# A change to a kernel

A Trainium2 kernel in raw Bass. Each change is traced through the code before it is run; then its result is given, and at the end why.

## The inputs

From the reference program:

~~~python
D_MODEL = 1024
BATCH = 1
SEQ = 1024
DEPTH = 1
DEC_BATCH = 8
DEC_SEQ = 4
PAST_LEN = 4096
PAGE_SIZE = 128
D_MIX = D_MODEL
HG_WIDTH = D_MIX // 2
HG_HEADS = 4
HG_DK = HG_WIDTH // HG_HEADS
HG_DV = HG_DK
HG_CHUNK = 64
NSA_WIDTH = D_MIX - HG_WIDTH
NSA_HEADS = 8
NSA_DK = NSA_WIDTH // NSA_HEADS
NSA_KV_HEADS = 2
NSA_GROUP = NSA_HEADS // NSA_KV_HEADS
CMP_STRIDE = 16
CMP_BLOCK = 32
CMP_PARTS = CMP_BLOCK // CMP_STRIDE
CMP_HIDDEN = 4 * NSA_DK
SLC_BLOCK = 64
SLC_TOPK = 16
WINDOW = 512
WIN_QBLOCK = 128
SLC_QBLOCK = 16
N_KV_SLOTS = 4
D_FF = 2816
CONV_W = 3
EPS = 1e-6
COL_KV = N_KV_SLOTS * NSA_KV_HEADS * NSA_DK
COL_WIN = 2 * NSA_KV_HEADS * NSA_DK
COL_GATE = 3 * NSA_HEADS
SPLITS = (HG_WIDTH, HG_WIDTH, HG_WIDTH, HG_WIDTH, NSA_WIDTH, COL_KV, COL_WIN, COL_GATE)
D_IN = 4 * HG_WIDTH + NSA_WIDTH + COL_KV + COL_WIN + COL_GATE
kernel_name = "hgrn2_nsa_convffn_hybrid_step"
_drawn_inputs = setup_inputs
def setup_inputs(seed: int = 0) -> dict:
    key = jax.random.key(seed)
    ks = jax.random.split(key, 24)
    f32 = jnp.float32
    nrm = lambda k, shape, scale=1.0: scale * jax.random.normal(k, shape, f32)
    n_pages = PAST_LEN // PAGE_SIZE
    n_used = DEC_BATCH * n_pages
    n_pool = n_used + n_used // 4
    win_len = min(WINDOW, PAST_LEN)
    page_table = jax.random.permutation(ks[3], n_pool)[:n_used].reshape(DEC_BATCH, n_pages).astype(jnp.int32)
    return {
        "x_prompt": nrm(ks[0], (BATCH, SEQ, D_MODEL)),
        "x_sample": nrm(ks[1], (DEC_BATCH, DEC_SEQ, D_MODEL)),
        "cache_nsa_kv": nrm(ks[2], (DEPTH, n_pool, PAGE_SIZE, N_KV_SLOTS, NSA_KV_HEADS, NSA_DK)),
        "cache_win_kv": nrm(ks[4], (DEPTH, DEC_BATCH, win_len, 2, NSA_KV_HEADS, NSA_DK)),
        "state_hgrn": nrm(ks[5], (DEPTH, DEC_BATCH, HG_HEADS, HG_DK, HG_DV), 0.3),
        "state_ffn_conv": nrm(ks[6], (DEPTH, DEC_BATCH, CONV_W - 1, D_FF)),
        "page_table": page_table,
        "norm1": 1.0 + nrm(ks[7], (DEPTH, D_MODEL), 0.05),
        "w_in": nrm(ks[8], (DEPTH, D_MODEL, D_IN), D_MODEL ** -0.5),
        "hg_lb_logits": nrm(ks[9], (DEPTH + 1, HG_WIDTH)),
        "hg_norm": 1.0 + nrm(ks[10], (DEPTH, HG_WIDTH), 0.05),
        "cmp_pe": nrm(ks[11], (DEPTH, 2, CMP_PARTS, CMP_STRIDE, NSA_DK), 0.5),
        "cmp_w1": nrm(ks[12], (DEPTH, 2, CMP_PARTS, CMP_STRIDE, NSA_DK, CMP_HIDDEN), (CMP_BLOCK * NSA_DK) ** -0.5),
        "cmp_w2": nrm(ks[13], (DEPTH, 2, CMP_HIDDEN, NSA_DK), CMP_HIDDEN ** -0.5),
        "w_out": nrm(ks[14], (DEPTH, D_MIX, D_MODEL), D_MIX ** -0.5),
        "norm2": 1.0 + nrm(ks[15], (DEPTH, D_MODEL), 0.05),
        "w_gate": nrm(ks[16], (DEPTH, D_MODEL, D_FF), D_MODEL ** -0.5),
        "w_val": nrm(ks[17], (DEPTH, D_MODEL, D_FF), D_MODEL ** -0.5),
        "conv_w": nrm(ks[18], (DEPTH, CONV_W, D_FF), CONV_W ** -0.5),
        "conv_b": nrm(ks[19], (DEPTH, D_FF), 0.02),
        "w_down": nrm(ks[20], (DEPTH, D_FF, D_MODEL), D_FF ** -0.5),
        "norm_f": 1.0 + nrm(ks[21], (D_MODEL,), 0.05),
    }
def setup_inputs(seed=0):
    import zlib
    import numpy as np
    out = dict(_drawn_inputs(seed))
    spreads = {}
    factors = {'conv_b': 5.743}
    for name, (base, spread) in spreads.items():
        noise = np.random.default_rng([zlib.crc32(name.encode()), seed]).standard_normal(out[name].shape)
        drawn = base * np.exp(spread * noise) if base else spread * noise
        out[name] = jnp.asarray(drawn.astype(out[name].dtype))
    for name, factor in factors.items():
        out[name] = (out[name] * factor).astype(out[name].dtype)
    return out
~~~

## The kernel

This version passes the check below. Parts that the changes do not touch are left out, as marked.

~~~python
from contextlib import ExitStack
import concourse.bass as bass
from concourse import mybir
F32 = mybir.dt.float32
F32R = mybir.dt.float32r
I32 = mybir.dt.int32
U32 = mybir.dt.uint32
ALU = mybir.AluOpType
ACT = mybir.ActivationFunctionType
AX = mybir.AxisListType
P = 128
D = 1024
KD = D // P
T = 1024
DB, DS = 8, 4
DT = DB * DS
TOK = T + DT
NT = T // P + 1
# ... lines 19 to 26 left out
FF = 2816
# ... lines 28 to 36 left out
    def __init__(self, eng, sem, base=0):
        self.eng, self.sem, self.base, self.n = eng, sem, base, 0
# ... lines 39 to 48 left out
    at = np.arange(P + DT)
# ... lines 50 to 56 left out
    row = np.arange(P)
# ... lines 58 to 70 left out
def project_in(nc, io, keep, scratch, consts_sb):
    qh, fg, qn = keep["qh"], keep["fg"], keep["qn"]
    ident = consts_sb["ident"]
# ... lines 74 to 78 left out
    LW = D_IN - 6 * HGW
# ... lines 80 to 91 left out
    with ExitStack() as ctx:
        sb = lambda name, shape, dt=F32: ctx.enter_context(nc.sbuf_tensor(name, shape, dt))
        sem = lambda name: ctx.enter_context(nc.semaphore(name))
        with ExitStack() as place:
            kk = place.enter_context(nc.sbuf_tensor("kk", [P, HH, TOK], F32))
# ... lines 97 to 112 left out
        two = lambda name, shape: ctx.enter_context(nc.sbuf_tensor(name, shape, F32R))
        xH, xL = two("xH", [P, KD, TOK]), two("xL", [P, KD, TOK])
        raw = sb("raw1", [P, KD, LW])
# ... lines 116 to 118 left out
        bank = [ctx.enter_context(nc.psum_tensor(f"pj{i}", [P, 512], F32)) for i in range(8)]
# ... lines 120 to 128 left out
        xH_ready, wH_ready, wL_ready = sem("p1_xH_ready"), sem("p1_wH_ready"), sem("p1_wL_ready")
# ... lines 130 to 134 left out
        sig_ready, f_ready, logf_ready, a_ready = sem("p1_sig_ready"), sem("p1_f_ready"), sem("p1_logf_ready"), sem("p1_a_ready")
# ... lines 136 to 139 left out
        def evacuate(eng, u, kind, g, a, n0, nw, copy, gate=None):
# ... lines 141 to 173 left out
        def _(sp):
# ... lines 175 to 186 left out
            flat = io["page_table"].rearrange("b (h p) -> (b h) p", h=2)
# ... lines 188 to 220 left out
        def _(act):
# ... lines 222 to 231 left out
            def high(t, h):
# ... lines 233 to 262 left out
            def queries(h):
                nc.scalar.activation(qh[:, h, :], qh[:, h, :], ACT.Silu).then_inc(sig_ready, 1)
# ... lines 265 to 277 left out
        def _(dve):
# ... lines 279 to 313 left out
            step = Steps(dve, lb_step)
# ... lines 315 to 324 left out
            step = Steps(dve, idx_step)
# ... lines 326 to 388 left out
def prompt_attention(nc, io, keep, scratch, consts_sb):
    ident = consts_sb["ident"]
# ... lines 391 to 396 left out
    AHEAD = 2
# ... lines 398 to 419 left out
    NU = len(units)
# ... lines 421 to 430 left out
    def merged(i):
        back = units[i].groups if 0 <= i < NU else 0
        front = units[i + AHEAD].fills if i + AHEAD < NU else 0
# ... lines 434 to 440 left out
    with ExitStack() as ctx:
        sb = lambda name, shape, dt=F32: ctx.enter_context(nc.sbuf_tensor("a4_" + name, shape, dt))
        sem = lambda name: ctx.enter_context(nc.semaphore("p4_" + name))
        vv, kk, qs = keep["vv"], keep["kk"], keep["qs"]
        KT = [keep["KTa"], sb("KTb", [P, 2, 2, T], F32R)]
        Q = [keep["Qa"], sb("Qb", [P, R, T], F32R)]
# ... lines 447 to 466 left out
        s_ready, max_ready, e_ready, c_ready, p_ready = (sem(n) for n in ("s_ready", "max_ready", "e_ready", "c_ready", "p_ready"))
        cs_step, cs_ready, ce_ready, cd_step, cc_ready, cp_ready = (sem(n) for n in (
            "cs_step", "cs_ready", "ce_ready", "cd_step", "cc_ready", "cp_ready"))
        t_ready, h_ready, l_ready, pv_ready = (sem(n) for n in ("t_ready", "h_ready", "l_ready", "pv_ready"))
# ... lines 471 to 523 left out
        def _(act):
# ... lines 525 to 569 left out
            for i in range(-AHEAD, NU + 1):
                turned = 0
# ... lines 572 to 591 left out
        def _(dve):
# ... lines 593 to 660 left out
            for i in range(-AHEAD, NU + 1):
                order = merged(i)
                turned = 0
# ... lines 664 to 680 left out
        def _(pe):
            for e in range(4):
                if e == 3:
                    pe.wait_ge(kL_ready, 1)
                for b in range(4):
                    keys = kk[:, e // 2, 4 * (e % 2) + b].rearrange("p d x -> p (d x)")
# ... lines 687 to 776 left out
def project_out(nc, io, keep, scratch, consts_sb):
    ident, hH, hL = consts_sb["ident"], keep["hH"], keep["hL"]
    with ExitStack() as ctx:
        sb = lambda name, shape: ctx.enter_context(nc.sbuf_tensor("a5_" + name, shape, F32))
        sem = lambda name: ctx.enter_context(nc.semaphore("p5_" + name))
# ... lines 782 to 790 left out
        to = [ctx.enter_context(nc.psum_tensor(f"to{i}", [P, 4, P], F32)) for i in range(2)]
        py = [ctx.enter_context(nc.psum_tensor(f"py{i}", [P, 512], F32)) for i in range(4)]
        th = [ctx.enter_context(nc.psum_tensor(f"th{i}", [P, 4, P], F32)) for i in range(2)]
        soft = consts_sb["soft"]
        w_front_in, w_back_in = soft["p5_w_in0"], [sem(f"w_back_in{i}") for i in range(4)]
        wH_ready, wL_ready, oL_ready = sem("wH_ready"), sem("wL_ready"), sem("oL_ready")
        g2_in, x1_out = sem("g2_in"), [soft["p5_x1_out0"], soft["p5_x1_out1"]]
# ... lines 798 to 800 left out
                             "xs_ready", "hT_ready", "hT_kept"))
# ... lines 802 to 807 stand in the diff
        @block.sync
        def _(sp):
            sp.dma_start(g2[:], io["norm2"].rearrange("a (k p) -> p (a k)", p=P), allow_slow_non_contiguous=True).then_inc(g2_in, 16)
            for t in range(NT):
# ... lines 812 to 818 left out
                else:
# ... lines 820 to 825 stand in the diff
                r = rows_of(t)
                pool.wait_ge(rs_ready, 1)
                pool.wait_ge(o_in[t % 3], arrived(t))
                x = o[0:r, t % 3, 0:HGW].rearrange("p (h v) -> p h v", h=HH)
# ... lines 830 to 843 stand in the diff
        def _(act):
            act.wait_ge(var_ready, 1)
            nc.scalar.activation(rs[:], rs[:], ACT.Sqrt).then_inc(dev_ready, 1)
            for k in range(KD):
# ... lines 848 to 851 left out
                nc.scalar.copy(wH5[:, k], w5[k // 4][:, k % 4]).then_inc(wH_ready, 1)
            def high_of_o(t):
                r = rows_of(t)
                for h in range(2):
                    turned = h == 0 or t == NT - 1
# ... lines 857 to 862 left out
                    nc.scalar.copy(oH[:, t % 2, 4 * h:4 * h + 4, 0:r], to[h][:, :, 0:r] if turned else o_T(t)).then_inc(oT_kept, 1)
            high_of_o(0)
            for t in range(NT):
# ... lines 866 to 870 left out
                    act.wait_ge(ss_ready, t)
# ... lines 872 to 877 stand in the diff
            dve.wait_ge(dev_ready, 1)
            nc.vector.reciprocal(rs[:], rs[:]).then_inc(rs_ready, 1)
            for k in range(KD):
                dve.wait_ge(wH_ready, k + 1)
                nc.vector.tensor_tensor(wL5[:, k], w5[k // 4][:, k % 4], wH5[:, k].bitcast(F32), ALU.subtract).then_inc(wL_ready, 1)
            dve.wait_ge(g2_in, 16)
            def rest_of_o(t):
                r = rows_of(t)
                for h in range(2):
                    dve.wait_ge(oT_kept, 2 * t + h + 1)
                    nc.vector.tensor_tensor(oL[:, t % 2, 4 * h:4 * h + 4, 0:r], to[h][:, :, 0:r] if h == 0 or t == NT - 1 else o_T(t),
                                            oH[:, t % 2, 4 * h:4 * h + 4, 0:r].bitcast(F32), ALU.subtract).then_inc(oL_ready, 1)
# ... lines 890 to 929 left out
        def _(pe):
# ... lines 931 to 939 left out
            def turn_h(t):
                r = rows_of(t)
                pe.wait_ge(xs_ready, t + 1)
                for h in range(2):
                    if t >= 1:
                        pe.wait_ge(hT_kept, 2 * (t - 1) + h + 1)
# ... lines 946 to 954 stand in the diff
                for h in range(2):
                    if t >= 2:
                        pe.wait_ge(x1_ready, 2 * (t - 2) + h + 1)
                    for k in range(KD):
                        if t == 0 and h == 0:
                            pe.wait_ge(wL_ready, k + 1)
# ... lines 961 to 967 left out
def feed_forward(nc, io, keep, scratch, consts_sb):
    ident, yt, yc, small_tail = consts_sb["ident"], keep["yt"], keep["yc"], keep["tail_tok"]
    wdH, wdL, wraw, aH, aL = keep["wdH"], keep["wdL"], keep["wraw"], keep["aH"], keep["aL"]
    hH, hL = keep["hH"], keep["hL"]
    NF = FF // P
# ... lines 973 to 979 left out
    with ExitStack() as ctx:
        sb = lambda name, shape: ctx.enter_context(nc.sbuf_tensor("a6_" + name, shape, F32))
        sem = lambda name: ctx.enter_context(nc.semaphore("p6_" + name))
        aT = sb("aT", [P, NF, TOK])
# ... lines 984 to 1003 stand in the diff
        row_in = [sem(f"row_in{i}") for i in range(3)]
        y_out = [sem(f"y_out{i}") for i in range(3)]
        (nf_in, d_ready, y_ready, ss_ready, ms_ready, root_ready, out_step, out_ready, t_ready, t_kept, t_out) = (
            sem(n) for n in ("nf_in", "d_ready", "y_ready", "ss_ready", "ms_ready", "root_ready", "out_step", "out_ready",
                             "t_ready", "t_kept", "t_out"))
# ... lines 1009 to 1012 left out
        sample = lambda u, s: u[:, 2 + T:].rearrange("p (b t) -> p b t", b=DB)[:, :, s:s + DS]
        def finish(t):
# ... lines 1015 to 1022 left out
            dve.wait_ge(out_step, t + 1)
# ... lines 1024 to 1037 stand in the diff
                if t >= 3:
                    sp.wait_ge(y_out[t % 3], 16 * (t // 3))
# ... lines 1040 to 1046 stand in the diff
                    sp.wait_ge(wdL_ready, n - NS_W + 1)
                sp.dma_start(wraw[:, n % NS_W], w[:, 2 * g:2 * g + 2, c * QW:(c + 1) * QW]).then_inc(wd_in[n % NS_W], 16)
# ... lines 1049 to 1062 left out
        def _(pool):
# ... lines 1064 to 1068 left out
            pool.wait_ge(v_ready, NF + 2)
            for i in range(3):
                residual_in(i)
            pool.wait_ge(a_ready, NF + 1)
            pool.dma_start(normf, io["norm_f"].rearrange("(a n) -> a n", a=1).to_broadcast([P, D])).then_inc(nf_in, 16)
            for i in range(3 * NT):
# ... lines 1075 to 1080 left out
                    pool.dma_start(io["cv_s"][0].rearrange("b t f -> (b t) f"), small_tail[2:18, :]).then_inc(t_out, 16)
                if 1 <= i and i + 2 < 3 * NT:
# ... lines 1083 to 1090 stand in the diff
                nc.scalar.copy(wH[:, a].rearrange("p k n -> p (k n)"), raw[:, a].rearrange("p k n -> p (k n)")).then_inc(wH_ready, 1)
            def gate_tile(f, j, more):
                if more:
                    high_part(f + 1, 0)
                act.wait_ge(u_ready, f + 3)
                act.wait_ge(a_ready, f + 1)
# ... lines 1097 to 1099 left out
                nc.scalar.copy(sample(U[j], 2), bank[2][:, 320:352].rearrange("p (b t) -> p b t", b=DB)).then_inc(u_kept, 1)
                act.wait_ge(c_ready, f + 1)
                nc.scalar.activation(C[:], C[:], ACT.Gelu_apprx_tanh).then_inc(g_ready, 1)
# ... lines 1103 to 1111 left out
            def high_w(c, g):
                n = NGR * c + g
                if c >= 1 and g < NGR - 1:
                    act.wait_ge(w_used, (NGR - 1) * (c - 1) + g + 1)
# ... lines 1116 to 1118 left out
                nc.scalar.copy(wdH[:, 2 * g:2 * g + 2, :], wraw[:, n % NS_W]).then_inc(wdH_ready, 1)
# ... lines 1120 to 1137 left out
            act.wait_ge(v_ready, NF + 2)
            high_w(0, 0)
            act.wait_ge(a_ready, NFH + 1)
# ... lines 1141 to 1143 left out
            act.wait_ge(a_ready, NF + 1)
# ... lines 1145 to 1166 left out
                    squares(t - 1)
# ... lines 1168 to 1182 stand in the diff
            def product_tile(f, j, more):
                at = bass.ds(f, 1)
                if more:
                    rest(f + 1, 0)
                step = Steps(dve, c_step, 6 * f)
                u = U[j]
                nc.vector.tensor_copy(cwj[:, j, :], cw[:, at, :].rearrange("p o t -> p (o t)"))
                step(nc.vector.tensor_copy(sample(u, 0)[:, :, 0:2], pastT[:, at, :].rearrange("p o (b t) -> p (o b) t", b=DB)))
                dve.wait_ge(u_kept, f + 1)
                wj = lambda k: cwj[:, j, k:k + 1]
                c_p, c_s = C[:, 0:T], C[:, T:TOK].rearrange("p (b t) -> p b t", b=DB)
                step(nc.vector.tensor_scalar(c_p, prompt(u, 0), wj(0), wj(3), ALU.mult, ALU.add))
                step(nc.vector.tensor_scalar(c_s, sample(u, 0), wj(0), wj(3), ALU.mult, ALU.add))
                step(nc.vector.scalar_tensor_tensor(c_p, prompt(u, 1), wj(1), c_p, ALU.mult, ALU.add))
                step(nc.vector.scalar_tensor_tensor(c_s, sample(u, 1), wj(1), c_s, ALU.mult, ALU.add))
                nc.vector.scalar_tensor_tensor(c_p, prompt(u, 2), wj(2), c_p, ALU.mult, ALU.add)
                nc.vector.scalar_tensor_tensor(c_s, sample(u, 2), wj(2), c_s, ALU.mult, ALU.add).then_inc(c_ready, 1)
# ... lines 1200 to 1202 left out
                dve.wait_ge(g_ready, f + 2)
                dve.wait_ge(v_ready, f + 3)
# ... lines 1205 to 1207 left out
                last.then_inc(a_ready, 1)
                assert step.n == 6
                dve.wait_ge(a_ready, f + 2)
# ... lines 1211 to 1230 left out
            def add(i):
# ... lines 1232 to 1240 left out
                nc.vector.tensor_tensor(dst, dst, bank[t % 3][0:r, 0:QW], ALU.add).then_inc(y_ready, 1)
# ... lines 1242 to 1268 left out
            add(LASTD - 1)
# ... lines 1270 to 1283 stand in the diff
            with pe.Fori(0, NF // 2) as i:
                for j in range(2):
# ... lines 1286 to 1292 stand in the diff
                            for k in range(KD):
                                for part, (wp, hp) in enumerate(((wH, hH), (wH, hL), (wL, hH))):
                                    last = nc.tensor.matmul(bank[3 * a + n][:, 0:w], wp[:, a, k, :], hp[:, k, c0:c0 + w],
                                                            start=(k + part == 0), stop=(k == KD - 1 and part == 2))
                        last.then_inc((u_ready, v_ready)[a], 1)
            for i in range(LASTD):
# ... lines 1299 to 1302 left out
                for f in range(NF):
# ... lines 1304 to 1315 left out
                    elif t == NT - 1 and f % 2 == 1:
                        last.then_inc(w_used, 1)
                if i < 6:
# ... lines 1319 to 1322 left out
                    last.then_inc(t_ready, 1)
# ... lines 1324 to 1328 left out
def select(nc, io, keep, scratch, consts_sb):
    ident = consts_sb["ident"]
    z = scratch["z_tok"]
    NS = 8
# ... lines 1333 to 1335 left out
    with ExitStack() as ctx:
        sb = lambda name, shape, dt=F32: ctx.enter_context(nc.sbuf_tensor("a5_" + name, shape, dt))
        sem = lambda name: ctx.enter_context(nc.semaphore("p7_" + name))
# ... lines 1339 to 1350 left out
        qblk = sb("qblk", [P, DB, 32])
# ... lines 1352 to 1374 left out
        vv, kk, KT, Q, V2, qs = keep["vv"], keep["kk"], keep["KTa"], keep["Qa"], keep["V2a"], keep["qs"]
# ... lines 1376 to 1385 left out
        small_in, vn_in, q_in, setup = (sem(n) for n in (
# ... lines 1387 to 1389 left out
        q_ready, kn_ready, kn_kept, sig_ready, g_ready, g_step, g_kept = (sem(n) for n in (
# ... lines 1391 to 1393 left out
        c_step, c_max, c_exp, c_done, pc_turned, pc_step, pc_kept, imp_ready, k_step, sel_ready, exp_ready = (sem(n) for n in (
# ... lines 1395 to 1481 left out
        def _(act):
# ... lines 1483 to 1509 left out
            def turned(G):
# ... lines 1511 to 1521 left out
            def keys_high(e):
                act.wait_ge(kT_ready, e + 1)
                nc.scalar.mul(KT[:, 0, e // 2, 512 * (e % 2):512 * (e % 2) + 512], tr[e % 2][:], SCALE).then_inc(kH_ready, 1)
# ... lines 1525 to 1548 left out
        def _(dve):
# ... lines 1550 to 1585 left out
            def normalize(G):
                dve.wait_ge(c_exp, G + 1)
                cs(nc.vector.reciprocal(col[:, G, 1:2], col[:, G, 1:2]))
                nc.vector.tensor_scalar(Pc[:, 0:NCD - 1], Pc[:, 0:NCD - 1], col[:, G, 1:2], None, ALU.mult).then_inc(c_done, 1)
# ... lines 1590 to 1619 left out
            def turned(G):
# ... lines 1621 to 1701 left out
        def _(pe):
# ... lines 1703 to 1781 left out
            def turn_keys(e):
# ... lines 1783 to 1786 left out
                for b in range(4):
                    keys = kk[:, e // 2, 4 * (e % 2) + b].rearrange("p d x -> p (d x)")
# ... lines 1789 to 1833 left out
def compress_and_scan(nc, io, keep, scratch, consts_sb):
    ident = consts_sb["ident"]
    kcT_p, vc_p = keep["kcT_p"], keep["vc_p"]
    z = scratch["z_tok"]
    NS = 8
    NU = DB + 1
# ... lines 1840 to 1844 left out
    with ExitStack() as ctx:
        sb = lambda name, shape, dt=F32: ctx.enter_context(nc.sbuf_tensor("a3_" + name, shape, dt))
        sem = lambda name: ctx.enter_context(nc.semaphore("p3_" + name))
        w1L = sb("w1L", W1_SHAPE, F32R)
        w1 = keep["w1"]
# ... lines 1850 to 1856 stand in the diff
        brow = sb("brow", [2, 512])
# ... lines 1858 to 1860 left out
        qblk = sb("qblk", [P, DB, 32])
# ... lines 1862 to 1887 left out
        st = ctx.enter_context(nc.psum_tensor("cst", [P, 512], F32))
        w_in, q_in = sem("w_in"), sem("q_in")
        x_in = [consts_sb["soft"][f"p3_x_in{i}"] for i in range(3)]
        row_ready, row_kept, bias_ready, bias_kept, q_ready = (sem(n) for n in ("row_ready", "row_kept", "bias_ready", "bias_kept", "q_ready"))
        xt_clear = sem("xt_clear")
# ... lines 1893 to 1898 stand in the diff
        rows_kept, rows_turned = sem("rows_kept"), sem("rows_turned")
# ... lines 1900 to 1918 left out
        def turned(X2, u, s, k, g, a):
# ... lines 1920 to 1924 left out
        PAIRS = NS * DB
# ... lines 1926 to 1935 left out
        def bank(at, kind):
            return pt[(3 * at + kind) % 2]
# ... lines 1938 to 1957 left out
        def _(pool):
# ... lines 1959 to 1978 left out
            def scaled(n):
# ... lines 1980 to 1982 left out
                step = Steps(pool, sc_step, n)
# ... lines 1984 to 2097 left out
        def _(act):
            flat = lambda x, s: x[:, :, :, s].rearrange("p k q h -> p (k q) h")
# ... lines 2100 to 2116 left out
            def hidden(u, k):
                act.wait_ge(mm_ready, 2 * (NS * u + NS - 1) + k + 1)
                if u == 0:
                    act.wait_ge(bias_kept, 1)
                else:
                    act.wait_ge(c_ready, 2 * (u - 1) + k + 1)
                if u == DB:
                    nc.scalar.copy(prow[:, k, :], ph[2 * k][:, 0:256]).then_inc(rows_kept, 1)
# ... lines 2125 to 2135 left out
            def keep_scores(n):
                act.wait_ge(s_ready, 4 * (n + 1))
                if n >= 2:
                    act.wait_ge(s_out2[n % 2], 16 * (n // 2))
                nc.scalar.copy(sx[:, n % 2, :], st[:]).then_inc(s_kept, 1)
            def high_parts(at, k):
                u, s = at // NS, at % NS
                act.wait_ge(t_ready[k], at + 1)
                if at >= 2:
                    act.wait_ge(mm_ready, 2 * (at - 2) + k + 1)
# ... lines 2146 to 2157 stand in the diff
                u, s = at // NS, at % NS
# ... lines 2159 to 2162 left out
                for k in range(2):
                    if at + 1 < LAST:
# ... lines 2165 to 2170 stand in the diff
                    squares(at // 2)
# ... lines 2172 to 2174 left out
        def _(dve):
            flat = lambda x, s: x[:, :, :, s].rearrange("p k q h -> p (k q) h")
# ... lines 2177 to 2230 left out
            def keep_blocks(u):
                dve.wait_ge(c_ready, 2 * u + 2)
                if u == DB:
                    nc.vector.tensor_scalar(kcT_p[:], st[0:DK, 0:P].rearrange("p (g n) -> p g n", g=NG)[:, :, 0:NCP - 1], SCALE, None, ALU.mult)
                    nc.vector.tensor_copy(vc_p[0:NCP - 1].rearrange("p g d -> p (g d)"), st[0:NCP - 1, 256:384]).then_inc(c_kept, 1)
# ... lines 2236 to 2238 left out
                nc.vector.tensor_copy(kvc[:, u % 2, :], st[:]).then_inc(c_kept, 1)
            def low_parts(at, k):
                u, s = at // NS, at % NS
                for g in range(NG):
                    dve.wait_ge(h_ready, 8 * at + 4 * k + 2 * g + 2)
                    for a in range(2):
                        hi = turned(XTH, u, s, k, g, a)
                        last = nc.vector.tensor_tensor(turned(XTL, u, s, k, g, a), split(bank(at, k)[:], u, k, g, a), hi.bitcast(F32), ALU.subtract)
                last.then_inc(l_ready, 1)
# ... lines 2248 to 2257 stand in the diff
                dve.wait_ge(w1H_ready, s + 1)
                nc.vector.tensor_tensor(flat(w1L, s), flat(w1, s), flat(w1H, s).bitcast(F32), ALU.subtract).then_inc(w1L_ready, 1)
# ... lines 2260 to 2265 stand in the diff
            for k in range(2):
                low_parts(0, k)
            keys(0)
            dve.wait_ge(row_ready, 1)
            nc.vector.tensor_copy(brow[:, 0:256], hg[0:2, 0:256])
            nc.vector.tensor_copy(brow[:, 256:512], st[0:2, 0:256]).then_inc(row_kept, 1)
            dve.wait_ge(q_in, 32)
            for g in range(NG):
# ... lines 2274 to 2279 stand in the diff
            weigh(0)
            for at in range(LAST):
                u, s = at // NS, at % NS
# ... lines 2283 to 2286 left out
                    keep_blocks(u - 1)
# ... lines 2288 to 2293 stand in the diff
                        results(n)
# ... lines 2295 to 2304 left out
        def _(pe):
            def turn(at, kind):
# ... lines 2307 to 2321 left out
                last.then_inc(t_ready[kind], 1)
# ... lines 2323 to 2338 left out
            def turn_prompt(k):
                pe.wait_ge(rows_kept, k + 1)
                for m in range(2):
                    last = nc.tensor.transpose(ph[2 * k + 1][:, P * m:P * m + P], prow[:, k, P * m:P * m + P], ident[:])
                last.then_inc(rows_turned, 1)
            def score(at):
                u, s = at // NS, at % NS
                if u == DB:
# ... lines 2347 to 2359 stand in the diff
                if u == 0:
# ... lines 2361 to 2369 left out
                last.then_inc(c_ready, 1)
# ... lines 2371 to 2377 left out
                last.then_inc(c_ready, 1)
# ... lines 2379 to 2472 left out
def hybrid_step(nc, io):
    with ExitStack() as ctx:
        sb = lambda name, shape: ctx.enter_context(nc.sbuf_tensor(name, shape, F32))
# ... lines 2476 to 2487 left out
        consts = {"ident": sb("ident", [P, P]), "in": ctx.enter_context(nc.semaphore("ident_in"))}
        with nc.Block() as block:
            @block.sync
            def _(sp):
                sp.dma_start(consts["ident"][:], io["c_ident"]).then_inc(consts["in"], 16)
# ... lines 2493 to 2499 stand in the diff
            keep["kcT_p"] = mid.enter_context(nc.sbuf_tensor("kcT_p", [DK, NG, NCP - 1], F32))
# ... lines 2501 to 2503 left out
            with ExitStack() as later:
# ... lines 2505 to 2538 left out
        with ExitStack() as high:
            at = lambda stack, name, shape, dt=F32: stack.enter_context(nc.sbuf_tensor(name, shape, dt))
            with ExitStack() as later:
# ... lines 2542 to 2547 left out
                with ExitStack() as tail:
                    keep["tail_tok"] = at(tail, "tail_tok", [2 * DB + 2, FF])
                keep["yt"] = at(later, "yt", [P, 3, D])
            keep["hH"] = at(high, "hH", [P, KD, TOK], F32R)
# ... lines 2552 to 2561 stand in the diff
            feed_forward(nc, io, keep, scratch, consts)
_INS = ["x_prompt", "x_sample", "cache_nsa_kv", "cache_win_kv", "state_hgrn", "state_ffn_conv", "page_table", "norm1", "w_in",
        "hg_lb_logits", "hg_norm", "cmp_pe", "cmp_w1", "cmp_w2", "w_out", "norm2", "w_gate", "w_val", "conv_w", "conv_b",
# ... lines 2565 to 2574 left out
    arrays, io = {}, {}
# ... lines 2576 to 2578 left out
        io[name] = nc.dram_tensor(f"in_{name}", a.shape, _mybir.dt.from_np(a.dtype), kind="ExternalInput").ap()
    for name, a in shape_constants().items():
        arrays[name] = a
        io[name] = nc.dram_tensor(name, a.shape, _mybir.dt.from_np(a.dtype), kind="ExternalInput").ap()
    for name, shape in _OUTS.items():
        io[name] = nc.dram_tensor(f"out_{name}", shape, _mybir.dt.float32, kind="ExternalOutput").ap()
# ... lines 2585 to 2587 left out
~~~

## The check

Each version is built for the chip and then run in the instruction-level simulator with its race detector on. The run must end, and the outputs must be finite and agree with the reference within bounds. A version can fail by a data race, a semaphore race, a deadlock, NaN or inf, wrong values, a read of memory that it has not written, or a refusal by the build. The simulator fills memory that was never written with NaN and refuses most reads of bytes that still belong to an earlier tile.

## Change 1, to the kernel above

~~~diff
--- before.py
+++ after.py
@@ -802,6 +802,9 @@
         hH_ready = sem("hH_ready")
         var_ready, dev_ready, rs_ready, scaled = (sem(n) for n in ("var_ready", "dev_ready", "rs_ready", "scaled"))
         rs = keep["hg_ss"]
+        NF = FF // P
+        conv = keep["conv_rows"]
+        conv_in, conv_turned, conv_kept = sem("conv_in"), sem("conv_turned"), sem("conv_kept")
         block = ctx.enter_context(nc.Block())
         arrived = lambda t: 48 * (t // 3 + 1) - (16 if t == NT - 1 else 0)
         o_T = lambda t: o[:, t % 3, HGW:D].rearrange("p (k c) -> p k c", k=4)
@@ -820,6 +823,13 @@
                     sp.dma_start(o[0:r, t % 3, :], scratch["o_mix"][t * P:t * P + r, :]).then_inc(o_in[t % 3], 16)
                 src = io["x_prompt"][0, t * P:(t + 1) * P, :] if t < NT - 1 else io["x_sample"].rearrange("b t d -> (b t) d")
                 sp.dma_start(x[0:r, t % 3, :], src).then_inc(o_in[t % 3], 16)
+                if t == 2:
+                    sp.dma_start(conv[0:3, :], io["conv_w"][0]).then_inc(conv_in, 16)
+                    sp.dma_start(conv[3:4, :], io["conv_b"]).then_inc(conv_in, 16)
+                    sp.dma_start(conv[32:32 + 2 * DB, :], io["state_ffn_conv"][0].rearrange("b t f -> (b t) f")).then_inc(conv_in, 16)
+            sp.wait_ge(conv_turned, 1)
+            for a, w in enumerate(("w_gate", "w_val")):
+                sp.dma_start(keep["raw"][:, a], io[w][0].rearrange("(k p) n -> p k n", p=P)[:, :, 0:P]).then_inc(soft[f"p6_wu_in{a}"], 16)
         @block.gpsimd
         def _(pool):
             def normalize(t):
@@ -830,14 +840,14 @@
                 nc.gpsimd.tensor_tensor(x, x, rs[0:r, t, :].unsqueeze(2).to_broadcast([r, HH, P]), ALU.mult).then_inc(scaled, 1)
             for k in range(4):
                 pool.dma_start(w5[1][:, k], io["w_out"][0, (4 + k) * P:(5 + k) * P, :]).then_inc(w_back_in[k], 16)
-            for t in range(2):
+            for t in range(3):
                 normalize(t)
             for t in range(NT):
                 r = rows_of(t)
                 pool.wait_ge(x1_ready, 2 * t + 2)
                 pool.dma_start(scratch["x1"][t * P:t * P + r, :], x1[0:r, t % 2, :]).then_inc(x1_out[t % 2], 16)
-                if t + 2 < NT:
-                    normalize(t + 2)
+                if t + 3 < NT:
+                    normalize(t + 3)
             pool.wait_ge(x1_out[0], 16 * 5)
             pool.wait_ge(x1_out[1], 16 * 4)
         @block.scalar
@@ -872,6 +882,11 @@
                 nc.scalar.activation(sq[0:r, :], x1[0:r, t % 2, :], ACT.Square, accum_out=ss[0:r, t:t + 1]).then_inc(ss_ready, 1)
                 act.wait_ge(ms_ready, t + 1)
                 nc.scalar.activation(rt[0:r, t:t + 1], ss[0:r, t:t + 1], ACT.Sqrt).then_inc(root_ready, 1)
+                if t == 3:
+                    act.wait_ge(conv_turned, 1)
+                    turned = to[1][:].rearrange("p k c -> p (k c)")
+                    nc.scalar.copy(keep["cw"][:].rearrange("p f j -> p (f j)"), turned[:, 0:4 * NF])
+                    nc.scalar.copy(keep["pastT"][:].rearrange("p f j -> p (f j)"), turned[:, 4 * NF:20 * NF]).then_inc(conv_kept, 1)
         @block.vector
         def _(dve):
             nc.vector.tensor_scalar(rs[:], rs[:], 1.0 / P, EPS, ALU.mult, ALU.add).then_inc(var_ready, 1)
@@ -946,9 +961,21 @@
                     for k in range(4):
                         last = nc.tensor.transpose(th[h][:, k, 0:r], xs[0:r, t % 2, (4 * h + k) * P:(4 * h + k + 1) * P], ident[0:r, 0:r])
                     last.then_inc(hT_ready, 1)
+            def turn_conv():
+                pe.wait_ge(conv_in, 48)
+                out = to[1][:].rearrange("p k c -> p (k c)")
+                for f in range(NF):
+                    nc.tensor.transpose(out[:, 4 * f:4 * f + 4], conv[0:4, f * P:(f + 1) * P], ident[0:4, 0:4])
+                for f in range(NF):
+                    last = nc.tensor.transpose(out[:, 4 * NF + 16 * f:4 * NF + 16 * f + 16], conv[32:48, f * P:(f + 1) * P], ident[32:48, 32:48])
+                last.then_inc(conv_turned, 1)
             turn_o(0)
             for t in range(NT):
                 r = rows_of(t)
+                if t == 3:
+                    turn_conv()
+                if t + 1 == NT - 1:
+                    pe.wait_ge(conv_kept, 1)
                 if t + 1 < NT:
                     turn_o(t + 1)
                 pe.wait_ge(oL_ready, 2 * t + 2)
@@ -984,20 +1011,17 @@
         raw, wH, wL = keep["raw"], keep["wH"], keep["wL"]
         U = [sb(f"U{i}", [P, UW]) for i in range(2)]
         C = sb("C", [P, TOK])
-        flat = aT[:].rearrange("p f t -> p (f t)")
-        small, past = flat[0:4, 0:FF], flat[0:2 * DB, FF:2 * FF]
-        cw = sb("cw", [P, NF, 4])
-        pastT = sb("pastT", [P, NF, 2 * DB])
+        cw, pastT = keep["cw"], keep["pastT"]
         tails = sb("tails", [P, NF, 2 * DB + 2])
         cwj = sb("cwj", [P, 2, 4])
         ss, rt = sb("ss", [P, NT]), sb("rt", [P, NT])
         bank = [ctx.enter_context(nc.psum_tensor(f"f{i}", [P, 512], F32)) for i in range(8)]
-        (small_in, cw_ready, cw_kept, past_kept, w_used, u_ready, v_ready, u_kept, c_step, c_ready, g_ready, a_ready) = (
-            sem(n) for n in ("small_in", "cw_ready", "cw_kept", "past_kept", "w_used", "u_ready", "v_ready", "u_kept", "c_step",
+        (u_clear, w_used, u_ready, v_ready, u_kept, c_step, c_ready, g_ready, a_ready) = (
+            sem(n) for n in ("u_clear", "w_used", "u_ready", "v_ready", "u_kept", "c_step",
                              "c_ready", "g_ready", "a_ready"))
         wH_ready, wL_ready = sem("wH_ready"), sem("wL_ready")
         wdH_ready, wdL_ready, aH_ready, aL_ready, a_used = (sem(n) for n in ("wdH_ready", "wdL_ready", "aH_ready", "aL_ready", "a_used"))
-        wu_in = [sem("wu_in0"), sem("wu_in1")]
+        wu_in = [consts_sb["soft"][f"p6_wu_in{a}"] for a in range(2)]
         wd_in = [consts_sb["soft"][f"p6_wd_in{i}"] for i in range(NS_W)]
         x1_in = [sem(f"x1_in{i}") for i in range(3)]
         part_out = [sem(f"part_out{i}") for i in range(3)]
@@ -1024,14 +1048,11 @@
             nc.vector.scalar_tensor_tensor(yt[0:r, t % 3, :], yt[0:r, t % 3, :], rt[0:r, t:t + 1], normf[0:r], ALU.mult, ALU.mult).then_inc(out_ready, 1)
         @block.sync
         def _(sp):
-            sp.dma_start(small[0:3, :], io["conv_w"][0]).then_inc(small_in, 16)
-            sp.dma_start(small[3:4, :], io["conv_b"]).then_inc(small_in, 16)
-            sp.dma_start(past, io["state_ffn_conv"][0].rearrange("b t f -> (b t) f")).then_inc(small_in, 16)
             wg = io["w_gate"][0].rearrange("(k p) n -> p k n", p=P)
             wv = io["w_val"][0].rearrange("(k p) n -> p k n", p=P)
-            with sp.Fori(0, NF) as f:
+            with sp.Fori(1, NF) as f:
                 for a, w in enumerate((wg, wv)):
-                    sp.wait_ge(wL_ready, 2 * f + a + 1)
+                    sp.wait_ge(wL_ready, 2 * f + a - 1)
                     sp.dma_start(raw[:, a], w[:, :, bass.ds(f * P, P)]).then_inc(wu_in[a], 16)
             def row_ready(t):
                 r = rows_of(t)
@@ -1040,7 +1061,7 @@
                 sp.dma_start(yt[0:r, t % 3, 0:3 * QW], scratch["y_part"][t * P:t * P + r, :]).then_inc(row_in[t % 3], 16)
                 sp.dma_start(yt[0:r, t % 3, 3 * QW:], scratch["x1"][t * P:t * P + r, 3 * QW:]).then_inc(row_in[t % 3], 16)
             w = io["w_down"][0].rearrange("(f p) n -> p f n", p=P)
-            sp.wait_ge(wL_ready, 2 * NF + 2)
+            sp.wait_ge(wL_ready, 2 * NF)
             for n in range(NQ * NGR):
                 c, g = n // NGR, n % NGR
                 if n >= NS_W:
@@ -1083,8 +1104,6 @@
                     residual_in(i + 2)
         @block.scalar
         def _(act):
-            act.wait_ge(cw_ready, 2)
-            nc.scalar.copy(pastT[:].rearrange("p f t -> p (f t)"), bank[7][:, 0:NF * 2 * DB]).then_inc(past_kept, 1)
             def high_part(f, a):
                 act.wait_ge((u_ready, v_ready)[a], f + 2)
                 act.wait_ge(wu_in[a], 16 * f + 16)
@@ -1168,15 +1187,11 @@
             squares(NT - 1)
         @block.vector
         def _(dve):
-            dve.wait_ge(cw_ready, 1)
-            nc.vector.tensor_copy(cw[:].rearrange("p f t -> p (f t)"), bank[6][:, 0:NF * 4]).then_inc(cw_kept, 1)
             for j in range(2):
-                nc.vector.memset(U[j][:, 0:2], 0.0).then_inc(cw_kept, 1)
-            dve.wait_ge(past_kept, 1)
-            dve.wait_ge(cw_kept, 3)
+                nc.vector.memset(U[j][:, 0:2], 0.0).then_inc(u_clear, 1)
+            dve.wait_ge(u_clear, 2)
             dve.sem_inc(a_ready, 1)
             dve.sem_inc(g_ready, 1)
-            dve.sem_inc(wL_ready, 2)
             def rest(f, a):
                 dve.wait_ge(wH_ready, 2 * f + a + 1)
                 nc.vector.tensor_tensor(wL[:, a], raw[:, a], wH[:, a].bitcast(F32), ALU.subtract).then_inc(wL_ready, 1)
@@ -1270,14 +1285,6 @@
             finish(NT - 1)
         @block.tensor
         def _(pe):
-            pe.wait_ge(small_in, 48)
-            for f in range(NF):
-                last = nc.tensor.transpose(bank[6][:, 4 * f:4 * f + 4], small[:, f * P:(f + 1) * P], ident[0:4, 0:4])
-            last.then_inc(cw_ready, 1)
-            for f in range(NF):
-                last = nc.tensor.transpose(bank[7][:, 16 * f:16 * f + 16], past[:, f * P:(f + 1) * P], ident[0:16, 0:16])
-            last.then_inc(cw_ready, 1)
-            pe.wait_ge(cw_kept, 1)
             pe.sem_inc(u_ready, 2)
             pe.sem_inc(v_ready, 2)
             pe.wait_ge(a_ready, 1)
@@ -1286,7 +1293,7 @@
                     f = 2 * i + j
                     pe.wait_ge(g_ready, f + 1)
                     for a in range(2):
-                        pe.wait_ge(wL_ready, 2 * f + a + 3)
+                        pe.wait_ge(wL_ready, 2 * f + a + 1)
                         if a == 1:
                             pe.wait_ge(a_ready, f + 1)
                         for n, (c0, w) in enumerate(PARTS):
@@ -1850,7 +1857,8 @@
         w1H = sb("w1H", W1_SHAPE, F32R)
         X = [sb(f"X{i}", [P, 2, 4, 512]) for i in range(3)]
         XTH, XTL = (sb(n, [P, 2, 2, NG, 258], F32R) for n in ("XTH", "XTL"))
-        KT = sb("KT", [P, 2, 512])
+        KTH, KTL = (sb(n, [P, 2, 512], F32R) for n in ("KTH", "KTL"))
+        qpH, qpL = (sb(n, [P, 2, 7 * 32], F32R) for n in ("qpH", "qpL"))
         hs = sb("hs", [P, 2, 2, NG, 256])
         w2 = sb("w2", [P, 2, 2, DK])
         bias = sb("bias", [P, 4])
@@ -1893,6 +1901,7 @@
         w1H_ready, w1L_ready = sem("w1H_ready"), sem("w1L_ready")
         t_ready = [sem(f"t_ready{i}") for i in range(3)]
         h_ready, l_ready, kt_ready, mm_ready = (sem(n) for n in ("h_ready", "l_ready", "kt_ready", "mm_ready"))
+        kh_ready, qp_ready = sem("kh_ready"), sem("qp_ready")
         s_ready, s_kept, hs_ready, c_ready, c_kept = (sem(n) for n in ("s_ready", "s_kept", "hs_ready", "c_ready", "c_kept"))
         s_out2 = [sem("s_out20"), sem("s_out21")]
         qa_step = sem("qa_step")
@@ -2146,12 +2155,20 @@
                 for g in range(NG):
                     for a in range(2):
                         nc.scalar.copy(turned(XTH, u, s, k, g, a), split(bank(at, k)[:], u, k, g, a)).then_inc(h_ready, 1)
+            def keys_high(at):
+                if at >= PAIRS:
+                    return
+                act.wait_ge(t_ready[2], at + 1)
+                if at >= 2:
+                    act.wait_ge(s_ready, at - 1)
+                nc.scalar.copy(KTH[:, at % 2, :], bank(at, 2)[:]).then_inc(kh_ready, 1)
             act.wait_ge(consts_sb["soft"]["p3_w1_in"], 16)
             for s in range(NS):
                 nc.scalar.copy(flat(w1H, s), flat(w1, s)).then_inc(w1H_ready, 1)
             act.wait_ge(xt_clear, 1)
             for k in range(2):
                 high_parts(0, k)
+            keys_high(0)
             act.wait_ge(hc_in, 64)
             exponentials(0)
             for at in range(LAST):
@@ -2165,6 +2182,7 @@
                         high_parts(at + 1, k)
                     if s == NS - 1:
                         hidden(u, k)
+                keys_high(at + 1)
                 if at % 2 == 0 and at // 2 + 1 < NN:
                     exponentials(at // 2 + 1)
                 if at % 2 == 1:
@@ -2248,10 +2266,14 @@
             def keys(at):
                 if at >= PAIRS:
                     return
-                dve.wait_ge(t_ready[2], at + 1)
-                if at >= 2:
-                    dve.wait_ge(s_ready, at - 1)
-                nc.vector.tensor_copy(KT[:, at % 2, :], bank(at, 2)[:]).then_inc(kt_ready, 1)
+                dve.wait_ge(kh_ready, at + 1)
+                nc.vector.tensor_tensor(KTL[:, at % 2, :], bank(at, 2)[:], KTH[:, at % 2, :].bitcast(F32), ALU.subtract).then_inc(kt_ready, 1)
+            def queries(u):
+                if u >= 2:
+                    dve.wait_ge(s_ready, NS * (u - 1))
+                nc.vector.tensor_copy(qpH[:, u % 2, 96:128], qblk[:, u, :]).then_inc(qp_ready, 1)
+                dve.wait_ge(qp_ready, 2 * u + 1)
+                nc.vector.tensor_tensor(qpL[:, u % 2, 96:128], qblk[:, u, :], qpH[:, u % 2, 96:128].bitcast(F32), ALU.subtract).then_inc(qp_ready, 1)
             nc.vector.memset(XTH[:].bitcast(F32), 0.0)
             nc.vector.memset(XTL[:].bitcast(F32), 0.0).then_inc(xt_clear, 1)
             for s in range(NS):
@@ -2260,6 +2282,8 @@
             nc.vector.memset(attT[:], 0.0)
             nc.vector.memset(keep["hg_ss"][:], 1.0)
             nc.vector.memset(ones[:], 1.0)
+            nc.vector.memset(qpH[:].bitcast(F32), 0.0)
+            nc.vector.memset(qpL[:].bitcast(F32), 0.0)
             nc.vector.memset(qblk[:], 0.0).then_inc(q_ready, 1)
             dve.wait_ge(q_ready, 1)
             dve.wait_ge(xt_clear, 1)
@@ -2274,6 +2298,9 @@
                 last = nc.vector.tensor_copy(qblk[DK * g:DK * g + DK, :, 16 * g:16 * g + 16].rearrange("p b (t r) -> p r b t", r=R),
                                              q_raw[DK * g:DK * g + DK].rearrange("p r (b t) -> p r b t", t=DS))
             last.then_inc(q_ready, 1)
+            dve.wait_ge(q_ready, 2)
+            for u in range(2):
+                queries(u)
             dve.wait_ge(bias_ready, 1)
             nc.vector.tensor_copy(bias[:], hg[:, 0:8].rearrange("p (c x) -> p c x", x=2)[:, :, 0]).then_inc(bias_kept, 1)
             dve.wait_ge(hc_in, 64)
@@ -2288,6 +2315,8 @@
                 if at + 1 < LAST:
                     low_parts(at + 1, 1)
                     keys(at + 1)
+                if 1 <= u < DB - 1 and s == 1:
+                    queries(u + 1)
                 if at % 2 == 0:
                     pairs(n)
                     if decode(n):
@@ -2347,13 +2376,17 @@
                     return
                 pe.wait_ge(kt_ready, at + 1)
                 if at == 0:
-                    pe.wait_ge(q_ready, 2)
                     pe.wait_ge(row_kept, 1)
                 elif s % 4 == 0:
                     pe.wait_ge(s_kept, at // 4)
                 if u >= 1 and s == 4:
                     pe.wait_ge(c_kept, u)
-                nc.tensor.matmul(st[32 * (s % 4):32 * (s % 4) + 32, :], qblk[:, u, :], KT[:, at % 2, :], start=True, stop=True).then_inc(s_ready, 1)
+                if s == 0:
+                    pe.wait_ge(qp_ready, 2 * u + 2)
+                at0 = 96 - 32 * (s % 4)
+                for part, (q, keys) in enumerate(((qpH, KTH), (qpL, KTH), (qpH, KTL))):
+                    last = nc.tensor.matmul(st[:], q[:, u % 2, at0:at0 + P], keys[:, at % 2, :], start=(s % 4 + part == 0), stop=(s % 4 == 3 and part == 2))
+                last.then_inc(s_ready, 1)
             def blocks(u):
                 n = 256 if u < DB else NCP
                 pe.wait_ge(hs_ready, 2 * u + 1)
@@ -2493,7 +2526,7 @@
                 sp.wait_ge(consts["in"], 16)
         consts["soft"] = {n: ctx.enter_context(nc.semaphore(n)) for n in (
             "p1_w_in0", "p1_cached", "p3_w1_in", "p3_x_in0", "p3_x_in1", "p3_x_in2", "p3_x_in3", "p5_w_in0", "p5_w_in1", "p5_x1_out0",
-            "p5_x1_out1", "p6_wd_in0", "p6_wd_in1", "p6_wd_in2", "p6_wd_in3", "p6_wd_in4", "p6_wd_in5", "p7_v_in0", "p7_v_in1", "p7_v_in2", "p7_o_out", "p7_mask_in", "p7_four_in")}
+            "p5_x1_out1", "p6_wd_in0", "p6_wd_in1", "p6_wd_in2", "p6_wd_in3", "p6_wd_in4", "p6_wd_in5", "p7_v_in0", "p7_v_in1", "p7_v_in2", "p7_o_out", "p6_wu_in0", "p6_wu_in1", "p7_mask_in", "p7_four_in")}
         first = max(s.num for s in [consts["in"], *consts["soft"].values()]) + 1
         keep = {"hg_ss": sb("hg_ss", [P, NT, HH])}
         with ExitStack() as mid:
@@ -2552,10 +2585,14 @@
             with ExitStack() as front:
                 keep["w5b"] = at(front, "w5b", [P, 4, D])
             keep["hL"] = at(high, "hL", [P, KD, TOK], F32R)
+            with ExitStack() as front:
+                keep["conv_rows"] = at(front, "conv_rows", [P, FF])
             keep["raw"] = at(high, "raw", [P, 2, KD, P])
             at(high, "behind_raw", [P, 4 * QW])
             keep["wH"] = at(high, "wH", [P, 2, KD, P], F32R)
             keep["wL"] = at(high, "wL", [P, 2, KD, P], F32R)
+            keep["cw"] = at(high, "cw", [P, FF // P, 4])
+            keep["pastT"] = at(high, "pastT", [P, FF // P, 2 * DB])
             clear_semaphores(nc, first)
             project_out(nc, io, keep, scratch, consts)
             clear_semaphores(nc, first)
~~~

### Trace

1. Hunks in order.
- 802: `conv` and semaphores conv_in, conv_turned, conv_kept.
- 820: SP loads conv rows at t == 2, then prefetches `raw` on p6_wu_in0/1.
- 830: pool normalizes three tiles ahead (o slots t % 3).
- 872: ACT copies `to[1]` into cw and pastT.
- 946: PE `turn_conv` into `to[1]`; a conv_kept wait at t = 7.
- 984–1286: feed_forward loses its conv loads and transposes; wL_ready loses its preset of 2; SP's Fori starts at 1; u_clear replaces cw_kept.
- 1850–2347: KT becomes KTH/KTL; queries become qpH/qpL; the score becomes three full-bank matmuls on `st`.
- 2493: two soft semaphores.
- 2552: conv_rows under `raw`; cw and pastT after wL.

2. Does conv_rows collide with live bytes? It is allocated after hL and released before `raw`, so it starts where raw starts. Its size is 2816 × 4 = 11264 bytes. raw is 2 × 8 × 128 × 4 = 8192 and behind_raw 4 × 256 × 4 = 4096 (QW is 256, since 3*QW: is the last quarter of 1024), in all 12288. So conv stays inside raw plus behind_raw. The prefetch overwrites it only after `sp.wait_ge(conv_turned, 1)`, which the last transpose increments; matmuls complete in program order. Closed.

3. Are all conv bytes that are read also written? Rows 0:3 come from conv_w, 3:4 from conv_b, and 32:48 from 16 state rows; 3 × 16 = 48 matches `pe.wait_ge(conv_in, 48)`. The transposes read 0:4 and 32:48. `ident[32:48, 32:48]` holds the unit diagonal at the same partition start as the data. Closed.

4. Columns of `to[1]`: 4f ends at 88 and 88 + 16f + 16 ends at 440, within 512. The copies take 0:88 to cw (p f j) and 88:440 to pastT (p f 16), the old layout.

5. Is `to[1]` free at t = 3? ACT and DVE read `to[h]` only for `h == 0 or t == NT - 1`, so bank 1 carries o only at t = 8. turn_o(8) is issued in trip 7 after `pe.wait_ge(conv_kept, 1)`. conv_kept rides the second ACT copy, and the ACT queue is strict FIFO. Lines 931–939 with turn_o's body are left out, but the readers show the use.

6. Can two TensorE writes collide in `to[1]`? conv[0:4] lies in row group 0 and conv[32:48] in row group 1, and both loops write the same bank with no wait between. The Trainium skill's PSUM page states that different row tiles may not access one bank at the same time, that software must order them, and that two such writes into one bank × quadrant raise PSUM_COLLISION. The previous code had both inputs at partition 0 and used two banks. At the seam, f = 21 of the first loop is followed at once by f = 0 of the second. Only that one seam is exposed. TensorE's program order on start and end narrows it but is not stated to keep two row tiles apart. Whether the simulator models this seam is not shown by the code. This stays an open risk.

7. Any cycle in project_out? SP issues conv at t = 2, before any wait that needs PE trip 3. ACT's `conv_turned` wait at t = 3 follows its x1 work of tile 3, which needs PE's trip-3 matmuls, issued after turn_conv. PE's trip-7 wait needs only ACT's trip 3. No cycle.

8. Normalize: trips give normalize(0,1,2), then normalize(3) after x1_ready 2, up to normalize(8) after x1 of tile 5. The slots 0, 1, 2 are distinct. normalize(t) waits `arrived(t)`: 48 for t = 2 and 48 × 3 − 16 = 128 for t = 8. SP's slot waits (812–818) are left out; x1_ready of tile t is the last use of slot t % 3 that the printed lines show.

9. feed_forward counts. wu_in is 16 after the prefetch. high_part(0, a) waits 16; the Fori's f = 1 makes 32, and f = 21 makes 352 = 16 × 21 + 16. The soft numbers lie below `first`, so the clear leaves them. SP at f = 1 waits wL_ready 1 and 2: rest(0,0) and rest(0,1) have read raw. At f = 21 it waits 41 and 42. PE at f = 0 waits 1 and 2 with no preset. The tail wait 2 * NF = 44 is rest(21,1). Consistent.

10. Removed waits: cw_ready, past_kept and small_in go with their producers. cw and pastT are written in project_out's block and read in the next one. u_clear reaches 2 by the two memsets. Banks 6 and 7 lose their conv transposes, so PE's cw_kept wait has nothing left to guard.

11. Do cw and pastT get overwritten before the last product tile? The DMA into wraw starts at wL_ready 44, before product_tile(21). wraw is 6 × 2 × 256 × 4 = 12288 if NS_W is 6 (six wd_in names), the size of raw plus behind_raw. yt is 12288, less than wH plus wL at 16384, and cw follows wL. The exact order (2542–2547) is left out; the sizes point to no overlap.

12. Keys: ACT waits t_ready[2] ≥ at + 1 and, from at = 2, s_ready ≥ at − 1, so KTH slot at % 2 is free. DVE waits kh_ready ≥ at + 1, then subtracts KTH from the bank and increments kt_ready. The two engines' reads of the bank are ordered by kh_ready. One input is PSUM and one SBUF, which is legal. KTL's reuse follows through ACT's s_ready wait. PE's kt_ready covers both reads.

13. New ACT–DVE coupling: can it cycle? keys_high(at + 1) precedes exponentials and squares in the trip, so a DVE trip waits for no later ACT work there. At s = 7 `hidden` comes first and waits mm_ready of that `at`, whose high and low parts were made a trip earlier. keep_scores must come before keys_high(4n + 6), because score(4n + 4) waits s_kept; its call site is left out (2159–2162 or 2171–2174). No printed cycle.

14. Queries: two calls before the loop give qp_ready 4. At at = 8u + 1, u = 1..6, queries(u + 1) waits s_ready ≥ 8u. keys(8u + 2), just before, already implies s_ready ≥ 8u + 1. PE at s = 0 waits 2u + 2, for u = 7 it is 16 = 8 × 2. The inner wait 2u + 1 guards qpL's read of qpH. The memsets of the zero flanks precede the q_ready wait on DVE.

15. Score windows: s % 4 = 0 gives columns 96:224, queries at rows 0:32; s % 4 = 3 gives 0:128, queries at rows 96:128. Width 7 × 32 = 224. start only at s % 4 = 0 part 0 clears the bank; the rest add zeros to other rows. `kvc` copies the whole of st, so blocks could not share the bank with scores mid-group before either; s = 4 waits c_kept u. The three F32R products drop only low × low. Values hold.

16. Space: compress_and_scan grows by 8192 − 4096 + 3584 = 7680 bytes and project_out by 1760; the totals cannot be formed.

17. The counts, layouts and reuse waits close. The riskiest new access is `to[1]`: its readers are closed by conv_turned and its next writer by `pe.wait_ge(conv_kept, 1)`. What remains is the row-group seam of step 6, a possible and not a certain fault, ahead of the unseen space totals. The forecast is a pass, with a bank conflict as the runner-up.

Verdict before the run: it passes the check (chance of passing: 68 in 100).

### Result

The version failed with a data race.

~~~text
PsumBankConflict: PSUM bank conflict (core 0): PE WRITE(to1) and the earlier PE WRITE(to1) both use PSUM bank 1, partitions 0-31, and nothing orders them: the earlier instruction is PE instruction #8536 and engine PE is only synchronized with PE instructions through #8454. PSUM collision: two Tensor Engine matmuls from different row tiles (stationary operands at SBUF partitions 0 and 32, tiling mode 32x128) write the same PSUM bank quadrant (partitions 0-127 and 0-127) without ordering. The PE array runs different row tiles of one tiling mode concurrently; on trn2 this is NRT error 1004 (PSUM_COLLISION) at 4 or more fp32 columns per matmul and silently wrong sums at 1-2 columns.
Prior Instruction I-18779 :  PE Matmult out=[dt.float32@to1_set+84:[[512, 128], [1, 4]]] in=[dt.float32@ident_set:[[128, 4], [1, 4]], dt.float32@conv_rows_set+2688:[[2816, 4], [1, 128]]] start_tensor_calc=True stop_tensor_calc=True is_transpose=True tile_size=(32, 128) tile_position=(0, 0) 
Current Instruction I-18780 :  PE Matmult out=[dt.float32@to1_set+88:[[512, 128], [1, 16]]] in=[dt.float32@ident_set+4128:[[128, 16], [1, 16]], dt.float32@conv_rows_set+90112:[[2816, 16], [1, 128]]] start_tensor_calc=True stop_tensor_calc=True is_transpose=True tile_size=(32, 128) tile_position=(32, 0) 
~~~

## Why change 1 failed

Another version passed the same check. Against the failing version (the hunks that bear on the fault; one other is left out):

~~~diff
--- before.py
+++ after.py
@@ -826,7 +826,7 @@
                 if t == 2:
                     sp.dma_start(conv[0:3, :], io["conv_w"][0]).then_inc(conv_in, 16)
                     sp.dma_start(conv[3:4, :], io["conv_b"]).then_inc(conv_in, 16)
-                    sp.dma_start(conv[32:32 + 2 * DB, :], io["state_ffn_conv"][0].rearrange("b t f -> (b t) f")).then_inc(conv_in, 16)
+                    sp.dma_start(conv[4:4 + 2 * DB, :], io["state_ffn_conv"][0].rearrange("b t f -> (b t) f")).then_inc(conv_in, 16)
             sp.wait_ge(conv_turned, 1)
             for a, w in enumerate(("w_gate", "w_val")):
                 sp.dma_start(keep["raw"][:, a], io[w][0].rearrange("(k p) n -> p k n", p=P)[:, :, 0:P]).then_inc(soft[f"p6_wu_in{a}"], 16)
@@ -885,8 +885,7 @@
                 if t == 3:
                     act.wait_ge(conv_turned, 1)
                     turned = to[1][:].rearrange("p k c -> p (k c)")
-                    nc.scalar.copy(keep["cw"][:].rearrange("p f j -> p (f j)"), turned[:, 0:4 * NF])
-                    nc.scalar.copy(keep["pastT"][:].rearrange("p f j -> p (f j)"), turned[:, 4 * NF:20 * NF]).then_inc(conv_kept, 1)
+                    nc.scalar.copy(keep["cw"][:].rearrange("p f j -> p (f j)"), turned[:, 0:20 * NF]).then_inc(conv_kept, 1)
         @block.vector
         def _(dve):
             nc.vector.tensor_scalar(rs[:], rs[:], 1.0 / P, EPS, ALU.mult, ALU.add).then_inc(var_ready, 1)
@@ -965,9 +964,7 @@
                 pe.wait_ge(conv_in, 48)
                 out = to[1][:].rearrange("p k c -> p (k c)")
                 for f in range(NF):
-                    nc.tensor.transpose(out[:, 4 * f:4 * f + 4], conv[0:4, f * P:(f + 1) * P], ident[0:4, 0:4])
-                for f in range(NF):
-                    last = nc.tensor.transpose(out[:, 4 * NF + 16 * f:4 * NF + 16 * f + 16], conv[32:48, f * P:(f + 1) * P], ident[32:48, 32:48])
+                    last = nc.tensor.transpose(out[:, 20 * f:20 * f + 20], conv[0:20, f * P:(f + 1) * P], ident[0:20, 0:20])
                 last.then_inc(conv_turned, 1)
             turn_o(0)
             for t in range(NT):
@@ -1201,8 +1198,8 @@
                     rest(f + 1, 0)
                 step = Steps(dve, c_step, 6 * f)
                 u = U[j]
-                nc.vector.tensor_copy(cwj[:, j, :], cw[:, at, :].rearrange("p o t -> p (o t)"))
-                step(nc.vector.tensor_copy(sample(u, 0)[:, :, 0:2], pastT[:, at, :].rearrange("p o (b t) -> p (o b) t", b=DB)))
+                nc.vector.tensor_copy(cwj[:, j, :], cw[:, at, 0:4].rearrange("p o t -> p (o t)"))
+                step(nc.vector.tensor_copy(sample(u, 0)[:, :, 0:2], cw[:, at, 4:20].rearrange("p o (b t) -> p (o b) t", b=DB)))
                 dve.wait_ge(u_kept, f + 1)
                 wj = lambda k: cwj[:, j, k:k + 1]
                 c_p, c_s = C[:, 0:T], C[:, T:TOK].rearrange("p (b t) -> p b t", b=DB)
@@ -2591,8 +2588,7 @@
             at(high, "behind_raw", [P, 4 * QW])
             keep["wH"] = at(high, "wH", [P, 2, KD, P], F32R)
             keep["wL"] = at(high, "wL", [P, 2, KD, P], F32R)
-            keep["cw"] = at(high, "cw", [P, FF // P, 4])
-            keep["pastT"] = at(high, "pastT", [P, FF // P, 2 * DB])
+            keep["cw"] = at(high, "cw", [P, FF // P, 4 + 2 * DB])
             clear_semaphores(nc, first)
             project_out(nc, io, keep, scratch, consts)
             clear_semaphores(nc, first)
~~~

`turn_conv` runs two loops of transposes into one bank, `to[1]`. The first takes `conv[0:4, ...]`, the second `conv[32:48, ...]`. The message's pair is the seam: the f = 21 transpose of the first loop (offset +84, columns 84:88, `tile_position=(0, 0)`) and the f = 0 transpose of the second (+88, columns 88:104, `tile_position=(32, 0)`). The columns are disjoint, but both write all 128 partitions of bank 1, and no wait stands between them.

The deciding rule is in the message and in the Trainium skill's PSUM page: different row tiles may not write one PSUM bank at the same time, and software must order them. The issue order of PE is not such an ordering.

The repair moves the state rows to `conv[4:4 + 2 * DB, :]` and makes one transpose of `conv[0:20, ...]` per f. Every operand then starts at partition 0, in one row tile, so the cause is gone. 22 × 20 = 440 columns still fit the bank; the merged `cw` and its readers follow the new interleaved layout.

A chip would be exposed too: the page measured error 1004 for two such writes from 4 fp32 columns per matmul, and these write 4 and 16. This kernel on a chip: not run.

The trace in hindsight. Step 6 found the exact seam and cited the rule, then let it go: "Only that one seam is exposed" and "This stays an open risk". One unordered pair is enough for a race detector, and "only" is too narrow: with no wait inside or between the two loops, no wait orders any transpose of the first loop against any of the second. It counted "TensorE's program order on start and end narrows it" as relief while conceding that this "is not stated to keep two row tiles apart"; the page says software must synchronize row tiles. The printed `conv[0:4, ...]` and `conv[32:48, ...]`, one `out`, and no wait between the loops settled it before the run. Step 17 ranked it as "possible and not a certain fault"; the lack of order is there on every schedule.

Step 3 is true for what it asks, whether the bytes that are read are written; that the start at partition 32 selects another row tile came only in step 6. Step 13's cycle check left the `keep_scores` call site open; no printed hunk of the passing version touches those lines, and the message reports no fault there.

To carry over. When a change makes TensorE transposes or matmuls of one tiling mode write one PSUM bank and quadrant from operands at different 32-partition starts (0 and 32 here), look for a wait or an explicit drain between the two row tiles; disjoint columns and PE issue order do not replace it.
